# A change to a kernel

A Trainium2 kernel in raw Bass. Each change is traced through the code before it is run; then its result is given, and at the end why.

## The inputs

From the reference program:

~~~python
D_MODEL = 1024
BATCH = 1
SEQ = 512
DEPTH = 1
N_MEM = 256
EPS = 1e-6
D_RNN = D_MODEL
LRU_BLOCKS = 8
LRU_BLOCK = D_RNN // LRU_BLOCKS
LRU_C = 8.0
CONV_W = 4
FOX_HEADS = 8
FOX_HEAD_DIM = D_MODEL // FOX_HEADS
D_FOX = FOX_HEADS * FOX_HEAD_DIM
Q_BLOCK = 128
MEM_HEADS = 4
MEM_HEAD_DIM = D_MODEL // MEM_HEADS
D_MEMATT = MEM_HEADS * MEM_HEAD_DIM
N_BRANCH = 3
D_FF = 4 * D_MODEL
OFF_LRU = 0
OFF_Q = OFF_LRU + D_RNN
OFF_K = OFF_Q + D_FOX
OFF_V = OFF_K + D_FOX
OFF_MQ = OFF_V + D_FOX
OFF_GATE = OFF_MQ + D_MEMATT
OFF_F = OFF_GATE + N_BRANCH * D_MODEL
N_IN = OFF_F + FOX_HEADS
kernel_name = 'hybrid_rglru_fox_memory_block'
_drawn_inputs = setup_inputs
def setup_inputs(seed: int = 0) -> dict:
    key = jax.random.key(seed)
    ks = jax.random.split(key, 26)
    f32 = jnp.float32
    def nrm(k, shape, fan_in):
        return jax.random.normal(k, shape, f32) * (fan_in ** -0.5)
    def gain(k):
        return 1.0 + 0.02 * jax.random.normal(k, (DEPTH, D_MODEL), f32)
    def small(k, shape):
        return 0.01 * jax.random.normal(k, shape, f32)
    a_c = jax.random.uniform(ks[8], (DEPTH, D_RNN), f32, minval=0.9, maxval=0.999)
    a0 = a_c ** (1.0 / LRU_C)
    lru_lambda = jnp.log(a0) - jnp.log1p(-a0)
    return {
        'x': jax.random.normal(ks[0], (BATCH, SEQ, D_MODEL), f32),
        'mem': jax.random.normal(ks[1], (BATCH, N_MEM, D_MODEL), f32),
        'g_mix_pre': gain(ks[2]),
        'w_in': nrm(ks[3], (DEPTH, D_MODEL, N_IN), D_MODEL),
        'conv_w': nrm(ks[4], (DEPTH, CONV_W, D_RNN), CONV_W),
        'conv_b': small(ks[5], (DEPTH, D_RNN)),
        'w_r': nrm(ks[6], (DEPTH, LRU_BLOCKS, LRU_BLOCK, LRU_BLOCK), LRU_BLOCK),
        'b_r': small(ks[7], (DEPTH, LRU_BLOCKS, LRU_BLOCK)),
        'w_i': nrm(ks[9], (DEPTH, LRU_BLOCKS, LRU_BLOCK, LRU_BLOCK), LRU_BLOCK),
        'b_i': small(ks[10], (DEPTH, LRU_BLOCKS, LRU_BLOCK)),
        'lru_lambda': lru_lambda,
        'b_f': jax.random.uniform(ks[11], (DEPTH, FOX_HEADS), f32, minval=1.0, maxval=6.0),
        'g_mem': gain(ks[12]),
        'w_mem_kv': nrm(ks[13], (DEPTH, D_MODEL, 2 * D_MEMATT), D_MODEL),
        'b_gate': small(ks[14], (DEPTH, N_BRANCH, D_MODEL)),
        'w_pa': nrm(ks[15], (DEPTH, D_RNN, D_MODEL), D_RNN),
        'w_pb': nrm(ks[16], (DEPTH, D_FOX, D_MODEL), D_FOX),
        'w_pc': nrm(ks[17], (DEPTH, D_MEMATT, D_MODEL), D_MEMATT),
        'w_o': nrm(ks[18], (DEPTH, D_MODEL, D_MODEL), D_MODEL),
        'g_mix_post': gain(ks[19]),
        'g_mlp_pre': gain(ks[20]),
        'w_up': nrm(ks[21], (DEPTH, D_MODEL, D_FF), D_MODEL),
        'w_down': nrm(ks[22], (DEPTH, D_FF, D_MODEL), D_FF),
        'g_mlp_post': gain(ks[23]),
    }
def setup_inputs(seed=0):
    import zlib
    import numpy as np
    out = dict(_drawn_inputs(seed))
    spreads = {}
    factors = {'g_mix_pre': 3.254,
     'b_r': 64.0,
     'b_i': 64.0,
     'g_mem': 8.0,
     'b_gate': 24.585,
     'g_mix_post': 10.343,
     'g_mlp_pre': 43.203,
     'g_mlp_post': 61.891,
     'conv_b': 8.0}
    for name, (base, spread) in spreads.items():
        noise = np.random.default_rng([zlib.crc32(name.encode()), seed]).standard_normal(out[name].shape)
        drawn = base * np.exp(spread * noise) if base else spread * noise
        out[name] = __import__('jax').numpy.asarray(drawn.astype(out[name].dtype))
    for name, factor in factors.items():
        out[name] = (out[name] * factor).astype(out[name].dtype)
    return out
~~~

## The kernel

This version passes the check below. Parts that the changes do not touch are left out, as marked.

~~~python
from contextlib import ExitStack
import numpy as np
import concourse.bass as bass
from concourse import mybir
F32 = mybir.dt.float32
F32R = mybir.dt.float32r
ALU = mybir.AluOpType
ACT = mybir.ActivationFunctionType
AX = mybir.AxisListType
P = 128
T = 512
NT = T // P
D = 1024
KD = D // P
NM = 256
MT = NM // P
# ... lines 17 to 33 left out
SLOTS = 4
# ... lines 35 to 48 left out
        self.base, self.uses, self.first = {}, {}, {}
        n, use, last = 0, [0] * SLOTS, [None] * SLOTS
# ... lines 51 to 69 left out
    def before(self, phase, i, s):
        slots = PHASES[phase][0]
        size = len(slots)
        slot = slots[s % size]
        for back in range(s - 1, -1, -1):
            if slots[back % size] == slot:
                return i * size + (self.base[phase] + back + 1)
        earlier = self.first[phase][slot]
        if isinstance(i, int) and i == 0:
            return None if earlier is None else self.base[phase] + earlier + 1
        wrapped = s - 1
        while slots[wrapped % size] != slot:
            wrapped -= 1
        if earlier is not None:
            wrapped = max(wrapped, earlier)
        return i * size + (self.base[phase] + wrapped + 1)
# ... lines 86 to 92 left out
        self.eng, self.sem, self.n, self.i, self.per = eng, sem, 0, None, 0
# ... lines 94 to 97 left out
    def enter(self, i, per, first=0):
        self.n -= per * first
        self.i, self.per, self.start = i, per, self.n
    def leave(self, end):
        assert self.n - self.start == self.per, (self.n - self.start, self.per)
        self.n = self.start + self.per * end
        self.i = None
def block_program(nc, x, mem, g_mix_pre, w_in, conv_w, conv_b, w_r, b_r, w_i, b_i, lru_lambda,
# ... lines 106 to 110 left out
    with ctx:
# ... lines 112 to 116 left out
        def sem(name):
            return ctx.enter_context(nc.semaphore(name))
# ... lines 119 to 122 left out
        yc = at("yc", Y0, [2, KD, T], F32R)
        ya = at("ya", Y1, [2, KD, T], F32R)
        yb = at("yb", Y0, [2, KD, T], F32R)
# ... lines 126 to 134 left out
        mem_k = at("mem_k", Y1 + 16, [2, KD, NM], F32R)
# ... lines 136 to 160 left out
        prod = at("prod", E + 16, [2, T])
# ... lines 162 to 168 stand in the diff
        c_all = at("c_all", TMP + 12, [2, T])
        h1 = at("h1", TMP, [NT, D])
        g_post_all = at("g_post_all", E, [D])
        g_pre2_all = at("g_pre2_all", E + 4, [D])
        g_post2_all = at("g_post2_all", E + 8, [D])
        normed = at("normed", E + 12, [2, D])
        square_out2 = at("square_out2", E + 20, [D])
        square_out4 = at("square_out4", Y0 + 16, [D])
        u2 = at("u2", Y0, [NT, D])
        u2T = at("u2T", UT, [2, KD, T], F32R)
# ... lines 179 to 181 left out
        down_sum = at("down_sum", MG, [NT, D])
        ident = at("ident", CONST, [P])
# ... lines 184 to 187 left out
        stat = at("stat", CONST + 2.875, [4, 8])
# ... lines 189 to 191 left out
        ps = ctx.enter_context(nc.psum_tensor("ps", [P, 8, T], F32))
        c_dram = nc.dram_tensor("c_scratch", [2, FOX_HEADS, T], F32, kind="Internal").ap()
        slot_loaded = [sem(f"slot_loaded{s}") for s in range(SLOTS)]
        hi_done, lo_done, unit_used = sem("hi_done"), sem("lo_done"), sem("unit_used")
# ... lines 196 to 201 left out
        norm_sum, norm_var, norm_std = sem("norm_sum"), sem("norm_var"), sem("norm_std")
# ... lines 203 to 214 left out
        yc_done, yc_hi, yc_lo = sem("yc_done"), sem("yc_hi"), sem("yc_lo")
# ... lines 216 to 226 left out
        v_copied, vt_done, vt_hi, vt_lo = (
            sem("v_copied"), sem("vt_done"), sem("vt_hi"), sem("vt_lo"))
        fs_done, fs_read, fs_min, fs_exp, fs_p = (
            sem("fs_done"), sem("fs_read"), sem("fs_min"), sem("fs_exp"), sem("fs_p"))
        ft_done, ft_hi, ft_lo = sem("ft_done"), sem("ft_hi"), sem("ft_lo")
        yb_done, yb_hi, yb_lo = sem("yb_done"), sem("yb_hi"), sem("yb_lo")
# ... lines 233 to 239 stand in the diff
        u2_turned, u2_hi, pair_free = sem("u2_turned"), sem("u2_hi"), sem("pair_free")
# ... lines 241 to 243 left out
            sem("down_done"))
# ... lines 245 to 254 stand in the diff
        proj_v = {"a": w_pa.rearrange("o (k p) n -> p (o k) n", p=P),
# ... lines 256 to 263 left out
        def _(sp):
            def cols(view, start):
                return view[:, :, bass.ds(start, P)]
            def load(phase, i, s, src):
                slot = units.slot(phase, s)
                used = units.before(phase, i, s)
                if used is not None:
                    sp.wait_ge(lo_done, used)
                dst = raw[:, slot]
# ... lines 273 to 290 left out
            def lru_loads(i):
                load("lru", i, 0, cols(w_in_v, i * P))
                load("lru", i, 1, cols(w_in_v, i * P + GATE_OFF["c"]))
# ... lines 294 to 300 stand in the diff
            with sp.Fori(1, KD) as i:
                lru_loads(i)
                sp.wait_ge(wri_lo, i)
                for g in range(2):
                    sp.dma_start(w_ri_raw[:, g], wri_v[g][:, bass.ds(i, 1)]).then_inc(wri_landed, 16)
# ... lines 306 to 319 left out
            with sp.Fori(1, 5) as n:
                i = From1(n)
                for s in range(8):
                    load("mlp", i, s, cols(w_up_v, i * D + s * P))
# ... lines 324 to 330 stand in the diff
        def _(pool):
            link = Chain(pool, pool_link)
            link(nc.gpsimd.memset(ident[:], 0.0))
# ... lines 334 to 372 left out
            with pool.Fori(0, FOX_HEADS // 2 - 1) as i:
                for n in range(2):
                    pool.wait_ge(fs_min, i * 8 + 4 * (n + 1))
                    pool.dma_start(c_all[:, n], c_dram[1, bass.ds(i * 2 + (n + 2), 1)].partition_broadcast(P)[:, 0]).then_inc(c_landed[n], 16)
            pool.wait_ge(yb_lo, FOX_HEADS)
            for g, dst in ((g_mix_post, g_post_all), (g_mlp_pre, g_pre2_all), (g_mlp_post, g_post2_all)):
                pool.dma_start(dst[:], g.partition_broadcast(P)[:, 0]).then_inc(gains2_landed, 16)
            pool.dma_start(h1[:], x_v).then_inc(x2_landed, 16)
# ... lines 381 to 389 stand in the diff
            def split(phase, i, s):
                slot = units.slot(phase, s)
                act.wait_ge(slot_loaded[slot], units.loaded(phase, i, s))
                used = units.before(phase, i, s)
                if used is not None:
                    act.wait_ge(unit_used, used)
                A(ring[:, slot, 0], raw[:, slot], ACT.Copy).then_inc(hi_done, 1)
            def evac(ready, value, dst, src, done):
                act.wait_ge(ready, value)
                A(dst, src, ACT.Copy).then_inc(done, 1)
            nc.scalar.preload_act_table(ACT.Sqrt)
            act.wait_ge(mem_landed[0], 16)
            A(square_out[:], mem_in[:, 0], ACT.Square, accum_out=stat[:, 0, 0:1]).then_inc(norm_sum, 1)
# ... lines 403 to 410 stand in the diff
                split("mem_k", 0, m + 2)
                evac(unit_used, units.count("mem_k", 0, m), mem_k[:, 0, m], ps[:, 4 + m % 4, 0:NM], mem_k_hi)
# ... lines 413 to 448 left out
            def query(s):
# ... lines 450 to 458 left out
            def mem_turned(n):
                for j in range(MT):
                    evac(mt_done, 2 * n + j + 1, mem_pT[n % 2][:, 0, j], ps[:, 6 + j], mt_hi)
            def mem_out(n):
# ... lines 463 to 474 stand in the diff
                A(z_pad[:, CONV_W - 1:CONV_W - 1 + T], ps[:, 0], ACT.Copy).then_inc(z_copied, 1)
                act.wait_ge(wri_landed, i * 32 + 32)
                A(w_ri[:, 0], w_ri_raw[:], ACT.Copy).then_inc(wri_hi, 1)
                if not first:
                    lru_out(i - 1)
                split("lru", i, 3)
                act.wait_ge(xc_ready, i + 1)
                A(xcT[:, 0], xc[:], ACT.Copy).then_inc(xc_hi, 1)
                act.wait_ge(unit_used, units.count("lru", i, 1))
                A(gate[:, 0], ps[:, 1], ACT.Sigmoid, bias=col[:, BG + 2, one]).then_inc(gate_ready, 1)
                split("lru", i, 4)
                act.wait_ge(ri_done, i * 2 + 1)
                A(l_r[:], ps[:, 2], ACT.Sigmoid, bias=col[:, BR, one]).then_inc(lru_r, 1)
                act.wait_ge(lru_r, i + 1)
# ... lines 489 to 508 stand in the diff
                          bias=col[:, BG + "abc".index(b), bass.ds(i * 2 + s, 1)]).then_inc(gate_ready, 1)
                    for s in range(2):
                        split(phase, i, s + 4)
# ... lines 512 to 517 stand in the diff
                def scores(n):
                    for t in range(NT):
                        act.wait_ge(fs_done, i * 8 + 4 * n + t + 1)
                        A(fox_p[:, n, ROW[t]:ROW[t + 1]], ps[:, 2 + t, 0:(t + 1) * P], ACT.Identity,
                          bias=col[:, NQ + t, bass.ds(i * 2 + n, 1)], scale=-FOX_SCALE).then_inc(fs_read, 1)
                def exps(n):
                    for t in range(NT):
                        act.wait_ge(fs_min, i * 8 + 4 * n + t + 1)
                        p = fox_p[:, n, ROW[t]:ROW[t + 1]]
# ... lines 527 to 535 stand in the diff
                for s in range(4):
                    split("fox", i, s + 2)
                    evac(unit_used, units.count("fox", i, s), qk[:, s, 0], ps[:, s % 2], qk_hi)
                scores(0)
                exps(0)
# ... lines 541 to 555 stand in the diff
            def norm_after(t):
                act.wait_ge(*((wo_done, t + 1) if t < NT - 1 else (unit_used, units.count("w_o", 0, KD - 1))))
                A(square_out2[:], ps[:, 2 * t:2 * t + 2].rearrange("p b n -> p (b n)"), ACT.Square,
                  accum_out=stat[:, 0, t:t + 1]).then_inc(n2_sum, 1)
# ... lines 560 to 566 stand in the diff
            def u2_turn(t):
# ... lines 568 to 589 stand in the diff
                    act.wait_ge(n4_sum, t)
                A(square_out2[:], down_sum[:, t], ACT.Square, accum_out=stat[:, 0, t:t + 1]).then_inc(n4_sum, 1)
                act.wait_ge(n4_var, t + 1)
                A(stat[:, 2, t:t + 1], stat[:, 1, t:t + 1], ACT.Sqrt).then_inc(n4_std, 1)
        @block.vector
        def _(dve):
            V = nc.vector
            link = Chain(dve, dve_link)
            def split(phase, i, s):
                slot = units.slot(phase, s)
                dve.wait_ge(hi_done, units.count(phase, i, s))
                V.tensor_tensor(ring[:, slot, 1], raw[:, slot], ring[:, slot, 0].bitcast(F32),
                                ALU.subtract).then_inc(lo_done, 1)
            def evac(hi_sem, value, dst, src, hi, done):
                dve.wait_ge(hi_sem, value)
                V.tensor_tensor(dst, src, hi.bitcast(F32), ALU.subtract).then_inc(done, 1)
# ... lines 606 to 615 left out
            def variance(sums, value, lo, hi, done):
                dve.wait_ge(sums, value)
                V.tensor_scalar(stat[:, 1, lo:hi], stat[:, 0, lo:hi], 1.0 / D, EPS, ALU.mult, ALU.add).then_inc(done, 1)
# ... lines 619 to 641 stand in the diff
            V.tensor_copy(maskR[:], mask[:]).then_inc(consts_rounded, 1)
# ... lines 643 to 694 left out
            def mem_softmax(n):
                mem_max(n)
                mem_norm(n)
            def mem_turned(n):
                for j in range(MT):
                    evac(mt_hi, 2 * n + j + 1, mem_pT[n % 2][:, 1, j], ps[:, 6 + j], mem_pT[n % 2][:, 0, j], mt_lo)
            def mem_out(n):
                for f in range(2):
                    evac(yc_hi, 2 * n + f + 1, yc[:, 1, 2 * n + f], ps[:, MO_BANK[n] + f], yc[:, 0, 2 * n + f], yc_lo)
            def forget_sums(_):
                dve.wait_ge(f_soft, 1)
# ... lines 706 to 718 stand in the diff
                for w in range(1, CONV_W):
                    ins = V.scalar_tensor_tensor(out=xc[:], in0=z_pad[:, w:w + T], scalar=col[:, CW + w, one],
                                                 in1=xc[:], op0=ALU.mult, op1=ALU.add)
                    if w < CONV_W - 1:
                        link(ins)
                    else:
                        ins.then_inc(xc_ready, 1)
                dve.wait_ge(wri_hi, i + 1)
                V.tensor_tensor(w_ri[:, 1], w_ri_raw[:], w_ri[:, 0].bitcast(F32), ALU.subtract).then_inc(wri_lo, 1)
                evac(xc_hi, i + 1, xcT[:, 1], xc[:], xcT[:, 0], xc_lo)
                if not first:
                    lru_out(i - 1)
                split("lru", i, 3)
                split("lru", i, 4)
                if first:
                    dve.wait_ge(c_stored, 32)
                dve.wait_ge(gate_ready, i + 1)
                dve.wait_ge(unit_used, units.count("lru", i, 2))
                V.tensor_tensor(merged[:, one], gate[:, 0:1], ps[:, 4:5], ALU.mult).then_inc(merged_done, 1)
                dve.wait_ge(lru_tanh, i + 1)
                link(V.tensor_scalar_add(l_a[:], l_t[:], 1.0))
                link(V.reciprocal(l_m[:], l_a[:]))
# ... lines 741 to 763 stand in the diff
                        split(phase, i, s + 4)
                        dve.wait_ge(gate_ready, i * 2 + (BEFORE[b] + s + 1))
                        dve.wait_ge(unit_used, units.count(phase, i, 2 + s))
                        link(V.tensor_tensor(prod[:, s], gate[:, s], ps[:, banks[2 + s]], ALU.mult))
# ... lines 768 to 773 stand in the diff
                link.enter(i, 2)
                def mins(n):
                    dve.wait_ge(c_landed[n], i * 16 + 16)
                    for t in range(NT):
                        dve.wait_ge(fs_read, i * 8 + 4 * n + t + 1)
# ... lines 779 to 783 left out
                def norm(n):
                    dve.wait_ge(fs_exp, i * 8 + 4 * n + 4)
                    link(V.reciprocal(rows[:, 4 * n + 3], rows[:, 4 * n + 2]))
                    for t in range(NT):
# ... lines 788 to 797 stand in the diff
                def out_b(n, bank):
                    one = bass.ds(i * 2 + n, 1)
                    evac(yb_hi, i * 2 + n + 1, yb[:, 1, one], ps[:, bank:bank + 1], yb[:, 0, one], yb_lo)
                for s in range(4):
                    split("fox", i, s + 2)
                    evac(qk_hi, i * 4 + s + 1, qk[:, s, 1], ps[:, s % 2], qk[:, s, 0], qk_lo)
                mins(0)
# ... lines 805 to 818 stand in the diff
                split("w_o", 0, s + 2)
            dve.wait_ge(gains2_landed, 48)
            def norm_after(t):
                variance(n2_sum, t + 1, t, t + 1, n2_var)
                rstd(n2_std, t + 1, t, t + 1)
                if t >= 2:
                    dve.wait_ge(h1_ready, t - 1)
# ... lines 826 to 831 stand in the diff
                V.scalar_tensor_tensor(out=u2[:, t], in0=h1[:, t], scalar=stat[:, 3, 4 + t:5 + t],
                                       in1=g_pre2_all[:], op0=ALU.mult, op1=ALU.mult).then_inc(u2_ready, 1)
            def u2_turn(t):
                evac(u2_hi, t + 1, u2T[:, 1, :, t * P:(t + 1) * P],
# ... lines 836 to 848 stand in the diff
                    evac(up_hi, i * 8 + s + 1, actT[:, 1, s], relu2[:, s % 2], actT[:, 0, s], act_ready)
                for s in range(8, 15):
                    if not (final and s == 14):
                        split("mlp", i, s + 2)
                for t in range(NT):
                    if t == NT - 1 and not final:
                        split("mlp", i, 17)
                    if t < NT - 1:
                        dve.wait_ge(down_done, i * (NT - 1) + t + 1)
                    else:
                        dve.wait_ge(unit_used, units.count("mlp", i, 15))
                    V.tensor_tensor(down_sum[:, t], down_sum[:, t],
                                    ps[:, 2 * t:2 * t + 2].rearrange("p b n -> p (b n)"),
                                    ALU.add).then_inc(n4_in if final else pair_free, 1)
# ... lines 863 to 875 stand in the diff
                nc.tensor.matmul(dst, lhs(0), rhs(0), start=start, stop=False)
                nc.tensor.matmul(dst, lhs(0), rhs(1), start=False, stop=False)
# ... lines 878 to 890 stand in the diff
                                               src[:, k * P:(k + 1) * P], ident[:])
                return last
# ... lines 893 to 943 left out
            def mem_turn(n):
                pe.wait_ge(ms_p, 4 * n + 4)
                for j in range(MT):
                    if n:
                        pe.wait_ge(mt_lo, 2 * n - 1 + j)
                    for t in range(NT):
                        last = nc.tensor.transpose(ps[:, 6 + j, t * P:(t + 1) * P],
                                                   mem_p[:, n % 2, t, j * P:(j + 1) * P], ident[:])
                    last.then_inc(mt_done, 1)
            def mem_outputs(n):
# ... lines 954 to 956 left out
                for f in range(2):
                    for j in range(MT):
                        last = product(ps[:, MO_BANK[n] + f],
                                       lambda w: mem_v[:, w, j, n * NM + f * P:n * NM + (f + 1) * P],
                                       lambda w: mem_pT[n % 2][:, w, j], j == 0, j == MT - 1)
                    last.then_inc(yc_done, 1)
            def lru_in(s, i=0):
                columns("lru", i, s, ps[:, s], from_u)
# ... lines 965 to 971 stand in the diff
                    product(ps[:, 2 + n], lambda w: w_ri[:, w, n], lambda w: xcT[:, w], True, True).then_inc(ri_done, 1)
            for step in MEM_ORDER:
# ... lines 974 to 980 stand in the diff
                lru_in(1, i)
# ... lines 982 to 993 left out
            with pe.Fori(0, FOX_HEADS // 2) as i:
                def project(s, bank):
                    columns("fox", i, s, ps[:, bank], from_u)
                def scores(n):
                    for t in range(NT):
                        if n:
                            pe.wait_ge(fs_read, i * 8 + t + 1)
                        dst = ps[:, 2 + t, 0:(t + 1) * P]
# ... lines 1002 to 1005 left out
                def turn_v(n, bank):
                    pe.wait_ge(v_copied, i * 2 + n + 1)
                    for j in range(NT):
                        last = nc.tensor.transpose(ps[:, bank, j * P:(j + 1) * P], v_f[:, j * P:(j + 1) * P], ident[:])
# ... lines 1010 to 1028 stand in the diff
                pe.wait_ge(qk_lo, i * 4 + 1)
                project(2, 0)
                pe.wait_ge(qk_lo, i * 4 + 2)
                project(3, 1)
                scores(0)
                pe.wait_ge(qk_lo, i * 4 + 3)
# ... lines 1035 to 1047 stand in the diff
                    slot = units.slot(phase, s0 + k)
                    if k == 0:
                        before_tile(t)
                    for h in range(2):
                        last = product(ps[:, 2 * t + h], lambda w: left(w, k, t),
                                       lambda w: ring[:, slot, w, h * T:(h + 1) * T], k == 0, k == n_k - 1)
                    return last
                for k in range(n_k - LATE):
                    before_unit(k)
                    unit_ready(phase, i, s0 + k)
                    for t in range(NT):
                        last = tile(k, t)
                    last.then_inc(unit_used, 1)
                for t in range(NT):
                    for k in range(n_k - LATE, n_k):
# ... lines 1063 to 1065 left out
                        last = tile(k, t)
# ... lines 1067 to 1070 left out
            def bank_evacuated(t):
                if t == 2:
                    pe.wait_ge(gate_ready, 3 * KD)
                if t == 3:
# ... lines 1075 to 1091 stand in the diff
def kernel(**inputs):
    import concourse.bacc as bacc
# ... lines 1094 to 1104 left out
~~~

## The check

Each version is built for the chip and then run in the instruction-level simulator with its race detector on. The run must end, and the outputs must be finite and agree with the reference within bounds. A version can fail by a data race, a semaphore race, a deadlock, NaN or inf, wrong values, a read of memory that it has not written, or a refusal by the build. The simulator fills memory that was never written with NaN and refuses most reads of bytes that still belong to an earlier tile.

## Change 1, to the kernel above

~~~diff
--- before.py
+++ after.py
@@ -162,7 +162,9 @@
         qk = at("qk", Y1, [4, 2, T], F32R)
         v_h = at("v_h", Y1 + 16, [2, 2, NT, P], F32R)
         ROW = [P * t * (t + 1) // 2 for t in range(NT + 1)]
-        COL = [P * (NT * j - j * (j - 1) // 2) for j in range(NT + 1)]
+        TURNS = ((0,), (1, 3), (2,))
+        TURN_START = (0, NT * P, 2 * NT * P, ROW[NT])
+        TURN_BANK = ((6, 7, 0), (4, 5, 7))
         fox_pT = at("fox_pT", E, [2, 2, ROW[NT]], F32R)
         fox_p = at("fox_p", TMP, [2, ROW[NT]])
         v_f = at("v_f", TMP + 10, [T])
@@ -233,7 +235,7 @@
         c_landed = [sem("c_landed_a"), sem("c_landed_b")]
         gains2_landed, x2_landed = sem("gains2_landed"), sem("x2_landed")
         wo_done = sem("wo_done")
-        n2_ready = sem("n2_ready")
+        n2_ready, n4_ready, h1_last, y_last = sem("n2_ready"), sem("n4_ready"), sem("h1_last"), sem("y_last")
         n2_sum, n2_var, n2_std, h1_ready, n3_sum, n3_var, n3_std, u2_ready = (
             sem("n2_sum"), sem("n2_var"), sem("n2_std"), sem("h1_ready"), sem("n3_sum"),
             sem("n3_var"), sem("n3_std"), sem("u2_ready"))
@@ -245,10 +247,10 @@
         n4_in, n4_sum, n4_var, n4_std, y_ready, stored = (
             sem("n4_in"), sem("n4_sum"), sem("n4_var"), sem("n4_std"), sem("y_ready"), sem("stored"))
         block = ctx.enter_context(nc.Block())
-        MEM_ORDER = "q0 q1 q2 s0 q3 q4 s1 q5 t0 q6 o0 q7 s2 t1 s3 o1 t2 l0 o2 t3 l1 o3".split()
-        MEM_ORDER_EVAC = "q0 q1 q2 q3 s0 q4 q5 s1 t0 q6 o0 q7 f0 s2 t1 o1 s3 t2 o2 t3 o3".split()
-        MS_BANK, MO_BANK = (2, 4, 2, 4), (2, 0, 2, 4)
-        NORM_ORDER = "a0 a1 b0 a2 b1 c0 a3 b2 c1 w b3 c2 c3".split()
+        MEM_ORDER = "q0 q1 q2 s0 q3 q4 s1 q5 t0 q6 o0 t1 q7 s2 o1 s3 t2 l0 t3 o2 l1 o3".split()
+        MEM_ORDER_EVAC = "q0 q1 q2 q3 s0 q4 q5 s1 t0 q6 o0 t1 q7 f0 s2 o1 s3 t2 t3 o2 w0 o3".split()
+        MS_BANK, MO_BANK = (2, 4, 2, 4), (2, 0, 2, 6)
+        NORM_ORDER = "a0 a1 b0 a2 b1 a3 c0 b2 c1 w1 w2 b3 c2 c3".split()
         w_in_v = w_in.rearrange("o (k p) n -> p (o k) n", p=P)
         w_kv_v = w_mem_kv.rearrange("o (k p) n -> p (o k) n", p=P)
         w_up_v = w_up.rearrange("o (k p) n -> p (o k) n", p=P)
@@ -294,7 +296,6 @@
                 load("lru", i, 2, cols(proj_v["c"], i * P))
             wri_v = [w.rearrange("o h i j -> i (o h) j") for w in (w_r, w_i)]
             lru_loads(0)
-            sp.wait_ge(yc_lo, KD)
             sp.wait_ge(f_soft, 1)
             for g in range(2):
                 sp.dma_start(w_ri_raw[:, g], wri_v[g][:, 0]).then_inc(wri_landed, 16)
@@ -324,7 +325,7 @@
                 for s in range(8):
                     load("mlp", i, 8 + s, w_down_v[:, bass.ds(i * KD + s, 1)])
             for t in range(NT):
-                sp.wait_ge(y_ready, t + 1)
+                sp.wait_ge(*((y_ready, t + 1) if t < NT - 1 else (y_last, 1)))
                 sp.dma_start(out_v[:, t], down_sum[:, t]).then_inc(stored, 16)
             sp.wait_ge(stored, 16 * NT)
         @block.gpsimd
@@ -381,9 +382,12 @@
             pool.wait_ge(mg_lo, KD)
             nc.gpsimd.memset(down_sum[:], 0.0).then_inc(sums_zeroed, 1)
             pool.wait_ge(x2_landed, 16)
-            for t in range(NT):
+            for t in range(NT - 1):
                 pool.wait_ge(n2_ready, t + 1)
                 G.tensor_tensor(h1[:, t], h1[:, t], normed[:, t % 2], ALU.add).then_inc(h1_ready, 1)
+            for t in range(NT - 1):
+                pool.wait_ge(n4_ready, t + 1)
+                G.tensor_tensor(down_sum[:, t], down_sum[:, t], h1[:, t], ALU.add).then_inc(y_ready, 1)
         @block.scalar
         def _(act):
             A = nc.scalar.activation
@@ -403,8 +407,8 @@
             for t in range(MT):
                 act.wait_ge(norm_var, t + 1)
                 A(stat[:, 2, t:t + 1], stat[:, 1, t:t + 1], ACT.Sqrt).then_inc(norm_std, 1)
+            for t in range(MT):
                 split("mem_k", 0, t)
-            for t in range(MT):
                 evac(turned, t + 1, memT[:, 0, :, t * P:(t + 1) * P],
                      ps[:, 2 * t:2 * t + 2].rearrange("p b (k n) -> p (b k) n", n=P), turned_hi)
             for m in range(KD):
@@ -463,12 +467,13 @@
                 for f in range(2):
                     evac(yc_done, 2 * n + f + 1, yc[:, 0, 2 * n + f], ps[:, MO_BANK[n] + f], yc_hi)
             for step in MEM_ORDER_EVAC:
-                if step[0] != "f":
+                if step[0] == "w":
+                    split("lru", 0, 2)
+                elif step[0] != "f":
                     {"q": query, "s": mem_exp, "t": mem_turned, "o": mem_out}[step[0]](int(step[1]))
-            split("lru", 0, 2)
             def lru_out(i):
                 evac(lru_h, i + 1, ya[:, 0, bass.ds(i, 1)], l_h[:].rearrange("p (o t) -> p o t", o=1), ya_hi)
-            def lru(i, first, last):
+            def lru(i, first):
                 one = bass.ds(i, 1)
                 nc.scalar.preload_act_table(ACT.Sigmoid)
                 act.wait_ge(unit_used, units.count("lru", i, 0))
@@ -489,20 +494,19 @@
                 A(l_t[:], l_r[:], ACT.Tanh, scale=col[:, SP, one]).then_inc(lru_tanh, 1)
                 act.wait_ge(ri_done, i * 2 + 2)
                 A(l_i[:], ps[:, 3], ACT.Sigmoid, bias=col[:, BI, one]).then_inc(lru_i, 1)
-                if not last:
-                    split("lru", i, 5)
+                split("lru", i, 5)
                 act.wait_ge(lru_tanh, i + 1)
                 A(l_r[:], l_t[:], ACT.Sqrt, scale=4.0).then_inc(lru_sqrt, 1)
-            lru(0, True, False)
-            with act.Fori(1, KD - 1) as i:
-                lru(i, False, False)
-            lru(KD - 1, False, True)
+            lru(0, True)
+            with act.Fori(1, KD) as i:
+                lru(i, False)
             lru_out(KD - 1)
             def merge(phase, b, banks, last):
-                with act.Fori(0, KD // 2) as i:
+                def body(i, first):
                     nc.scalar.preload_act_table(ACT.Sigmoid)
                     for s in range(2):
-                        split(phase, i, s + 2)
+                        if not (first and s == 0):
+                            split(phase, i, s + 2)
                         act.wait_ge(unit_used, units.count(phase, i, s))
                         act.wait_ge(merged_done, i * 2 + BEFORE[b])
                         A(gate[:, s], ps[:, banks[s]], ACT.Sigmoid,
@@ -512,6 +516,9 @@
                         if last:
                             one = bass.ds(i * 2 + s, 1)
                             evac(merged_done, i * 2 + (BEFORE[b] + s + 1), mgT[:, 0, one], merged[:, one], mg_hi)
+                body(0, not last)
+                with act.Fori(1, KD // 2) as i:
+                    body(i, False)
             merge("merge_a", "a", (5, 6, 7, 4), False)
             act.wait_ge(c_cols_landed, 16 * NT)
             with act.Fori(0, FOX_HEADS // 2) as i:
@@ -527,9 +534,10 @@
                         A(p, p, ACT.Exp, bias=rows[:, 4 * n, t:t + 1], scale=-1.0,
                           accum_out=rows[:, 4 * n + 2, t:t + 1]).then_inc(fs_exp, 1)
                 def turned_p(n):
-                    for j in range(NT):
-                        evac(ft_done, i * 8 + 4 * n + j + 1, fox_pT[:, n, 0, COL[j]:COL[j + 1]],
-                             ps[:, 6 + j % 2, 0:(NT - j) * P], ft_hi)
+                    for g in range(3):
+                        c = slice(TURN_START[g], TURN_START[g + 1])
+                        evac(ft_done, i * 6 + 3 * n + g + 1, fox_pT[:, n, 0, c],
+                             ps[:, TURN_BANK[n][g], 0:c.stop - c.start], ft_hi)
                 def value(n, bank):
                     act.wait_ge(unit_used, units.count("fox", i, 4 + n))
                     A(v_f[:], ps[:, bank], ACT.Copy).then_inc(v_copied, 1)
@@ -541,15 +549,15 @@
                 split("fox", i, 6)
                 value(0, 0)
                 scores(1)
+                turned_p(0)
                 evac(vt_done, i * 2 + 1, v_h[:, 0, 0], ps[:, 1].rearrange("p (j n) -> p j n", n=P), vt_hi)
-                turned_p(0)
                 exps(1)
                 split("fox", i, 7)
-                value(1, 0)
+                value(1, 2)
                 turned_p(1)
-                evac(yb_done, i * 2 + 1, yb[:, 0, bass.ds(i * 2, 1)], ps[:, 2:3], yb_hi)
                 evac(vt_done, i * 2 + 2, v_h[:, 1, 0], ps[:, 1].rearrange("p (j n) -> p j n", n=P), vt_hi)
-                evac(yb_done, i * 2 + 2, yb[:, 0, bass.ds(i * 2 + 1, 1)], ps[:, 3:4], yb_hi)
+                evac(yb_done, i * 2 + 1, yb[:, 0, bass.ds(i * 2, 1)], ps[:, 3:4], yb_hi)
+                evac(yb_done, i * 2 + 2, yb[:, 0, bass.ds(i * 2 + 1, 1)], ps[:, 6:7], yb_hi)
             merge("merge_b", "b", (4, 5, 6, 7), True)
             for s in range(KD - 1):
                 split("w_o", 0, s + 2)
@@ -560,7 +568,7 @@
                 act.wait_ge(n2_var, t + 1)
                 A(stat[:, 2, t:t + 1], stat[:, 1, t:t + 1], ACT.Sqrt).then_inc(n2_std, 1)
             def norm_before(t):
-                act.wait_ge(h1_ready, t + 1)
+                act.wait_ge(*((h1_ready, t + 1) if t < NT - 1 else (h1_last, 1)))
                 A(square_out4[:], h1[:, t], ACT.Square, accum_out=stat[:, 0, 4 + t:5 + t]).then_inc(n3_sum, 1)
                 act.wait_ge(n3_var, t + 1)
                 A(stat[:, 2, 4 + t:5 + t], stat[:, 1, 4 + t:5 + t], ACT.Sqrt).then_inc(n3_std, 1)
@@ -568,22 +576,22 @@
                 evac(u2_turned, t + 1, u2T[:, 0, :, t * P:(t + 1) * P],
                      ps[:, 2 * t:2 * t + 2].rearrange("p b (k n) -> p (b k) n", n=P), u2_hi)
             for step in NORM_ORDER:
-                if step == "w":
-                    split("w_o", 0, KD + 1)
-                else:
-                    {"a": norm_after, "b": norm_before, "c": u2_turn}[step[0]](int(step[1]))
-            def mlp(i, final):
+                {"a": norm_after, "b": norm_before, "c": u2_turn,
+                 "w": lambda s: split("mlp", 0, s)}[step[0]](int(step[1]))
+            def mlp(i, first, final):
                 for s in range(8):
-                    split("mlp", i, s + 2)
+                    if not (first and s == 0):
+                        split("mlp", i, s + 2)
                     act.wait_ge(unit_used, units.count("mlp", i, s))
                     A(relu[:, s % 2], ps[:, s], ACT.Relu).then_inc(up_relu, 1)
                     evac(up_sq, i * 8 + s + 1, actT[:, 0, s], relu2[:, s % 2], up_hi)
                 for s in range(8, 16):
                     if not (final and s >= 14):
                         split("mlp", i, s + 2)
-            with act.Fori(0, 3) as i:
-                mlp(i, False)
-            mlp(3, True)
+            mlp(0, True, False)
+            with act.Fori(1, 3) as i:
+                mlp(i, False, False)
+            mlp(3, False, True)
             for t in range(NT):
                 act.wait_ge(n4_in, t + 1)
                 if t:
@@ -619,23 +627,22 @@
             def rstd(stds, value, lo, hi):
                 dve.wait_ge(stds, value)
                 link(V.reciprocal(stat[:, 3, lo:hi], stat[:, 2, lo:hi]))
+            variance(norm_sum, 1, 0, 1, norm_var)
             dve.wait_ge(mem_landed[1], 16)
             V.tensor_tensor_reduce(out=square_out3[:], in0=mem_in[:, 1], in1=mem_in[:, 1], scale=1.0, scalar=0.0,
                                    op0=ALU.mult, op1=ALU.add, accum_out=stat[:, 0, 1:2]).then_inc(dve_sum, 1)
-            variance(norm_sum, 1, 0, 1, norm_var)
             variance(dve_sum, 1, 1, 2, norm_var)
             dve.wait_ge(g_mem_landed, 16)
             for t in range(MT):
                 rstd(norm_std, t + 1, t, t + 1)
                 V.scalar_tensor_tensor(out=mem_in[:, t], in0=mem_in[:, t], scalar=stat[:, 3, t:t + 1],
                                        in1=g_mem_all[:], op0=ALU.mult, op1=ALU.mult).then_inc(normed_ready, 1)
-            split("mem_k", 0, 0)
-            split("mem_k", 0, 1)
             def turned_to(dst, n, t, bank):
                 evac(turned_hi, n + 1, dst[:, 1, :, t * P:(t + 1) * P],
                      ps[:, bank:bank + 2].rearrange("p b (k n) -> p (b k) n", n=P),
                      dst[:, 0, :, t * P:(t + 1) * P], turned_lo)
             for t in range(MT):
+                split("mem_k", 0, t)
                 turned_to(memT, t, t, 2 * t)
             dve.wait_ge(consts_ready, 2)
             V.tensor_copy(identR[:], ident[:]).then_inc(consts_rounded, 1)
@@ -706,13 +713,12 @@
                 link(V.tensor_tensor_scan(f_neg_c[q], f_ones[q], f_z[q], 0.0, ALU.mult, ALU.add))
                 V.tensor_scalar(f_c[q], f_neg_c[q], -1.0, None, ALU.mult).then_inc(f_c_ready, 1)
             for step in MEM_ORDER_EVAC:
-                {"q": query, "s": mem_softmax, "t": mem_turned, "o": mem_out, "f": forget_sums}[step[0]](int(step[1]))
+                {"w": lambda _: split("lru", 0, 2), "q": query, "s": mem_softmax, "t": mem_turned, "o": mem_out, "f": forget_sums}[step[0]](int(step[1]))
             link(V.memset(z_pad[:, 0:CONV_W - 1], 0.0))
-            split("lru", 0, 2)
             def lru_out(i):
                 one = bass.ds(i, 1)
                 evac(ya_hi, i + 1, ya[:, 1, one], l_h[:].rearrange("p (o t) -> p o t", o=1), ya[:, 0, one], ya_lo)
-            def lru(i, first, last):
+            def lru(i, first):
                 one = bass.ds(i, 1)
                 dve.wait_ge(z_copied, i + 1)
                 link(V.tensor_scalar(xc[:], z_pad[:, 0:T], col[:, CW, one], col[:, CB, one], ALU.mult, ALU.add))
@@ -741,23 +747,21 @@
                 V.tensor_scalar(l_a[:], l_m[:], 2.0, -1.0, ALU.mult, ALU.add)
                 dve.wait_ge(lru_i, i + 1)
                 link(V.tensor_tensor(l_i[:], l_i[:], xc[:], ALU.mult))
-                if not last:
-                    split("lru", i, 5)
+                split("lru", i, 5)
                 link(V.tensor_tensor(l_i[:], l_i[:], l_m[:], ALU.mult))
                 dve.wait_ge(lru_sqrt, i + 1)
                 link(V.tensor_tensor(l_i[:], l_i[:], l_r[:], ALU.mult))
                 V.tensor_tensor_scan(l_h[:], l_a[:], l_i[:], 0.0, ALU.mult, ALU.add).then_inc(lru_h, 1)
-            lru(0, True, False)
-            with dve.Fori(1, KD - 1) as i:
+            lru(0, True)
+            with dve.Fori(1, KD) as i:
                 link.enter(i, 8, 1)
-                lru(i, False, False)
-            link.leave(KD - 1)
-            lru(KD - 1, False, True)
+                lru(i, False)
+            link.leave(KD)
             lru_out(KD - 1)
             def merge(phase, b, banks, last):
-                with dve.Fori(0, KD // 2) as i:
-                    link.enter(i, 2)
-                    split(phase, i, 2)
+                def body(i, first):
+                    if not first:
+                        split(phase, i, 2)
                     split(phase, i, 3)
                     for s in range(2):
                         one = bass.ds(i * 2 + s, 1)
@@ -768,6 +772,10 @@
                         V.tensor_tensor(merged[:, one], merged[:, one], prod[:, s:s + 1], ALU.add).then_inc(merged_done, 1)
                         if last:
                             evac(mg_hi, i * 2 + s + 1, mgT[:, 1, one], merged[:, one], mgT[:, 0, one], mg_lo)
+                body(0, not last)
+                with dve.Fori(1, KD // 2) as i:
+                    link.enter(i, 2, 1)
+                    body(i, False)
                 link.leave(KD // 2)
             merge("merge_a", "a", (5, 6, 7, 4), False)
             with dve.Fori(0, FOX_HEADS // 2) as i:
@@ -788,10 +796,10 @@
                         p = fox_p[:, n, ROW[t]:ROW[t + 1]]
                         V.tensor_scalar(p, p, rows[:, 4 * n + 3, t:t + 1], None, ALU.mult).then_inc(fs_p, 1)
                 def turned_p(n):
-                    for j in range(NT):
-                        c = slice(COL[j], COL[j + 1])
-                        evac(ft_hi, i * 8 + 4 * n + j + 1, fox_pT[:, n, 1, c], ps[:, 6 + j % 2, 0:(NT - j) * P],
-                             fox_pT[:, n, 0, c], ft_lo)
+                    for g in range(3):
+                        c = slice(TURN_START[g], TURN_START[g + 1])
+                        evac(ft_hi, i * 6 + 3 * n + g + 1, fox_pT[:, n, 1, c],
+                             ps[:, TURN_BANK[n][g], 0:c.stop - c.start], fox_pT[:, n, 0, c], ft_lo)
                 def value(n, bank):
                     evac(vt_hi, i * 2 + n + 1, v_h[:, n, 1], ps[:, bank].rearrange("p (j n) -> p j n", n=P),
                          v_h[:, n, 0], vt_lo)
@@ -805,14 +813,14 @@
                 norm(0)
                 split("fox", i, 6)
                 mins(1)
+                turned_p(0)
                 value(0, 1)
-                turned_p(0)
                 norm(1)
                 split("fox", i, 7)
                 turned_p(1)
-                out_b(0, 2)
                 value(1, 1)
-                out_b(1, 3)
+                out_b(0, 3)
+                out_b(1, 6)
             link.leave(FOX_HEADS // 2)
             merge("merge_b", "b", (4, 5, 6, 7), True)
             for s in range(KD - 1):
@@ -826,6 +834,9 @@
                 V.scalar_tensor_tensor(out=normed[:, t % 2], in0=ps[:, 2 * t:2 * t + 2].rearrange("p b n -> p (b n)"),
                                        scalar=stat[:, 3, t:t + 1], in1=g_post_all[:],
                                        op0=ALU.mult, op1=ALU.mult).then_inc(n2_ready, 1)
+                if t == NT - 1:
+                    dve.wait_ge(n2_ready, NT)
+                    V.tensor_tensor(h1[:, t], h1[:, t], normed[:, t % 2], ALU.add).then_inc(h1_last, 1)
             def norm_before(t):
                 variance(n3_sum, t + 1, 4 + t, 5 + t, n3_var)
                 rstd(n3_std, t + 1, 4 + t, 5 + t)
@@ -836,13 +847,12 @@
                      ps[:, 2 * t:2 * t + 2].rearrange("p b (k n) -> p (b k) n", n=P),
                      u2T[:, 0, :, t * P:(t + 1) * P], pair_free)
             for step in NORM_ORDER:
-                if step == "w":
-                    split("w_o", 0, KD + 1)
-                else:
-                    {"a": norm_after, "b": norm_before, "c": u2_turn}[step[0]](int(step[1]))
-            def mlp(i, final):
+                {"a": norm_after, "b": norm_before, "c": u2_turn,
+                 "w": lambda s: split("mlp", 0, s)}[step[0]](int(step[1]))
+            def mlp(i, first, final):
                 for s in range(8):
-                    split("mlp", i, s + 2)
+                    if not (first and s == 0):
+                        split("mlp", i, s + 2)
                     dve.wait_ge(up_relu, i * 8 + s + 1)
                     V.scalar_tensor_tensor(out=relu2[:, s % 2], in0=ps[:, s], scalar=0.0, in1=relu[:, s % 2],
                                            op0=ALU.max, op1=ALU.mult).then_inc(up_sq, 1)
@@ -863,13 +873,16 @@
                     if final:
                         variance(n4_sum, t + 1, t, t + 1, n4_var)
                         rstd(n4_std, t + 1, t, t + 1)
-                        link(V.scalar_tensor_tensor(out=down_sum[:, t], in0=down_sum[:, t], scalar=stat[:, 3, t:t + 1],
-                                                    in1=g_post2_all[:], op0=ALU.mult, op1=ALU.mult))
-                        V.tensor_tensor(down_sum[:, t], down_sum[:, t], h1[:, t], ALU.add).then_inc(y_ready, 1)
+                        V.scalar_tensor_tensor(out=down_sum[:, t], in0=down_sum[:, t], scalar=stat[:, 3, t:t + 1],
+                                               in1=g_post2_all[:], op0=ALU.mult, op1=ALU.mult).then_inc(n4_ready, 1)
+                        if t == NT - 1:
+                            dve.wait_ge(n4_ready, NT)
+                            V.tensor_tensor(down_sum[:, t], down_sum[:, t], h1[:, t], ALU.add).then_inc(y_last, 1)
             dve.wait_ge(sums_zeroed, 1)
-            with dve.Fori(0, 3) as i:
-                mlp(i, False)
-            mlp(3, True)
+            mlp(0, True, False)
+            with dve.Fori(1, 3) as i:
+                mlp(i, False, False)
+            mlp(3, False, True)
         @block.tensor
         def _(pe):
             def product(dst, lhs, rhs, start, stop):
@@ -878,13 +891,16 @@
                 return nc.tensor.matmul(dst, lhs(1), rhs(0), start=False, stop=stop)
             def unit_ready(phase, i, s):
                 pe.wait_ge(lo_done, units.count(phase, i, s))
-            def columns(phase, i, s, dst, moving):
+            def columns(phase, i, s, dst, moving, before=None, used=True):
                 unit_ready(phase, i, s)
                 slot = units.slot(phase, s)
                 for k in range(KD):
+                    if before is not None:
+                        before(k)
                     last = product(dst, lambda h: ring[:, slot, h, k * P:(k + 1) * P],
                                    lambda h: moving(h, k), k == 0, k == KD - 1)
-                last.then_inc(unit_used, 1)
+                if used:
+                    last.then_inc(unit_used, 1)
             def turn(t, src, bank):
                 for k in range(KD):
                     last = nc.tensor.transpose(ps[:, bank + k // 4, (k % 4) * P:(k % 4 + 1) * P],
@@ -965,7 +981,8 @@
             def lru_rest(i):
                 if not (isinstance(i, int) and i == 0):
                     pe.wait_ge(merged_done, i)
-                columns("lru", i, 2, ps[:, 4], lambda h, k: yc[:, h, k])
+                columns("lru", i, 2, ps[:, 4], lambda h, k: yc[:, h, k],
+                        (lambda k: pe.wait_ge(yc_lo, k + 1)) if isinstance(i, int) else None)
                 pe.wait_ge(xc_lo, i + 1)
                 pe.wait_ge(wri_lo, i + 1)
                 for n in range(2):
@@ -974,7 +991,6 @@
                 if step == "l0":
                     pe.wait_ge(yc_lo, 4)
                 {"q": query, "s": mem_scores, "t": mem_turn, "o": mem_outputs, "l": lru_in}[step[0]](int(step[1]))
-            pe.wait_ge(yc_lo, KD)
             lru_rest(0)
             with pe.Fori(1, KD) as i:
                 lru_in(0, i)
@@ -1010,19 +1026,28 @@
                     last.then_inc(vt_done, 1)
                 def turn_p(n):
                     pe.wait_ge(fs_p, i * 8 + 4 * n + 4)
-                    for j in range(NT):
-                        if j >= 2 or n:
-                            pe.wait_ge(ft_lo, i * 8 + 4 * n + j - 1)
-                        for t in range(j, NT):
-                            last = nc.tensor.transpose(ps[:, 6 + j % 2, (t - j) * P:(t - j + 1) * P],
-                                                       fox_p[:, n, ROW[t] + j * P:ROW[t] + (j + 1) * P], ident[:])
+                    for g, keys in enumerate(TURNS):
+                        if n == 0 and g == 2:
+                            pe.wait_ge(v_copied, i * 2 + 1)
+                        if n == 1 and g == 2:
+                            pe.wait_ge(ft_lo, i * 6 + 2)
+                        at_col = 0
+                        for j in keys:
+                            for t in range(j, NT):
+                                last = nc.tensor.transpose(ps[:, TURN_BANK[n][g], at_col:at_col + P],
+                                                           fox_p[:, n, ROW[t] + j * P:ROW[t] + (j + 1) * P], ident[:])
+                                at_col += P
                         last.then_inc(ft_done, 1)
                 def outputs(n, bank):
                     pe.wait_ge(vt_lo, i * 2 + n + 1)
-                    for j in range(NT):
-                        pe.wait_ge(ft_lo, i * 8 + 4 * n + j + 1)
-                        last = product(ps[:, bank, j * P:T], lambda w: v_h[:, n, w, j],
-                                       lambda w: fox_pT[:, n, w, COL[j]:COL[j + 1]], j == 0, j == NT - 1)
+                    for g, keys in enumerate(TURNS):
+                        pe.wait_ge(ft_lo, i * 6 + 3 * n + g + 1)
+                        at_col = TURN_START[g]
+                        for j in keys:
+                            c = slice(at_col, at_col + (NT - j) * P)
+                            last = product(ps[:, bank, j * P:T], lambda w: v_h[:, n, w, j],
+                                           lambda w: fox_pT[:, n, w, c], g == 0, g == len(TURNS) - 1)
+                            at_col = c.stop
                     last.then_inc(yb_done, 1)
                 project(0, 0)
                 project(1, 1)
@@ -1035,13 +1060,15 @@
                 project(4, 0)
                 pe.wait_ge(qk_lo, i * 4 + 4)
                 scores(1)
+                turn_p(0)
                 turn_v(0, 1)
-                turn_p(0)
-                project(5, 0)
+                pe.wait_ge(fs_read, i * 8 + 5)
+                project(5, 2)
                 turn_p(1)
-                outputs(0, 2)
+                pe.wait_ge(vt_lo, i * 2 + 1)
                 turn_v(1, 1)
-                outputs(1, 3)
+                outputs(0, 3)
+                outputs(1, 6)
             merge("merge_b", "b", (4, 5, 6, 7), yb, yb_lo, FOX_HEADS)
             def rows_units(phase, i, s0, left, n_k, tile_done, before_unit, before_tile):
                 def tile(k, t):
@@ -1075,17 +1102,35 @@
                     pe.wait_ge(mg_lo, KD)
             rows_units("w_o", 0, 0, lambda w, k, t: mgT[:, w, k, t * P:(t + 1) * P], KD, wo_done,
                        lambda k: pe.wait_ge(mg_lo, k + 1), bank_evacuated)
-            for t in range(NT):
-                pe.wait_ge(u2_ready, t + 1)
-                turn(t, u2[:, t], 2 * t).then_inc(u2_turned, 1)
-            pe.wait_ge(pair_free, NT)
-            with pe.Fori(0, 4) as i:
-                for s in range(8):
-                    pe.wait_ge(pair_free, i * 4 + s // 2 + 1)
-                    columns("mlp", i, s, ps[:, s], lambda h, k: u2T[:, h, k])
+            def up(i, s, c=slice(0, T), used=True):
+                columns("mlp", i, s, ps[:, s, c], lambda h, k: u2T[:, h, k, c], used=used)
+            def down(i):
                 rows_units("mlp", i, 8, lambda w, k, t: actT[:, w, k, t * P:(t + 1) * P], 8, down_done,
                            lambda k: pe.wait_ge(act_ready, i * 8 + k + 1),
                            lambda t: pe.wait_ge(act_ready, i * 8 + 2 * t + 2))
+            def turn_u2(t):
+                pe.wait_ge(u2_ready, t + 1)
+                turn(t, u2[:, t], 2 * t).then_inc(u2_turned, 1)
+            HALF = (slice(0, T // 2), slice(T // 2, T))
+            turn_u2(0)
+            turn_u2(1)
+            pe.wait_ge(pair_free, 2)
+            up(0, 0, HALF[0], used=False)
+            turn_u2(2)
+            up(0, 1, HALF[0], used=False)
+            turn_u2(3)
+            up(0, 2, HALF[0], used=False)
+            pe.wait_ge(pair_free, NT)
+            for s in range(3):
+                up(0, s, HALF[1])
+            for s in range(3, 8):
+                up(0, s)
+            down(0)
+            with pe.Fori(1, 4) as i:
+                for s in range(8):
+                    pe.wait_ge(pair_free, i * 4 + s // 2 + 1)
+                    up(i, s)
+                down(i)
 _INS = ["x", "mem", "g_mix_pre", "w_in", "conv_w", "conv_b", "w_r", "b_r", "w_i", "b_i", "lru_lambda", "b_f",
         "g_mem", "w_mem_kv", "b_gate", "w_pa", "w_pb", "w_pc", "w_o", "g_mix_post", "g_mlp_pre", "w_up",
         "w_down", "g_mlp_post"]
~~~

### Trace

1. Hunks in order.
   - `COL` is replaced by `TURNS`, `TURN_START`, `TURN_BANK`.
   - New semaphores `n4_ready`, `h1_last`, `y_last`.
   - `MEM_ORDER`, `MEM_ORDER_EVAC`, `MO_BANK` (o3 moves to bank 6) and `NORM_ORDER` change.
   - SP drops its `yc_lo` wait before `w_ri_raw`, and stores row 3 on `y_last`.
   - Pool adds h1 for t=0..2 and the final residual for t=0..2.
   - ACT and DVE interleave the first `mem_k` splits, move the `lru` unit 2 split before o3, split `lru` unit 5 in the last trip too, and peel merge and mlp.
   - The fox part changes turn groups and banks (value 1 in bank 2, outputs in 3 and 6).
   - DVE takes row 3 of both residual adds.
   - PE gets per-k `yc_lo` waits, new fox waits, and half-width first `up` products.

2. fox_pT columns. Group 0 is j=0 with 4 tiles, columns 0 to 512. Group 1 is j=1 (3 tiles) and j=3 (1 tile), 512 to 1024. Group 2 is j=2 (2 tiles), 1024 to 1280 = `ROW[4]`. `outputs` walks the same starts with `at_col = c.stop`. Group 0 writes all 512 columns with start, so later products accumulate. Each transpose group is at most 512 fp32, one bank.

3. Fox banks, head 0. Turns go to 6, 7, 0. Bank 0 last held project(4), and `pe.wait_ge(v_copied, i * 2 + 1)` follows its only reader. Banks 6 and 7 of the previous trip are covered because DVE evacuates them before this trip's `fs_p`. `turn_v(0, 1)` comes after `qk_lo` i*4+4.

4. Fox banks, head 1. project(5) in bank 2 waits `fs_read` i*8+5, the read of scores(1) t=0. Banks 4 and 5 are covered by `fs_p` i*8+8, which depends on all score reads. Bank 7 waits `ft_lo` i*6+2, head 0's group 1. Output bank 3 is covered by the same `fs_p`, and bank 6 by `ft_lo` i*6+1. Next trip, bank 0 was released by the `ft_lo` i*6+3 wait in outputs(0).

5. Does v_f get overwritten early? ACT runs `evac(vt_done, i * 2 + 1, ...)` before `value(1, 2)`, so the transposes of head 0 are finished. Cycle check: ACT runs scores(1), turned_p(0), vt, exps(1), split 7; DVE runs norm(0), split 6, mins(1), turned_p(0), value, norm(1), split 7; PE runs scores(1), turn_p(0), turn_v(0), project(5). Each wait names earlier work, so no cycle.

6. LRU and merge peel. Unit `lru` 7,5 is numerically merge_a's unit 2: count 7*3+6 against the next base plus 3. Its slot equality lies in the omitted phase table. Both splitters skip that unit only in merge_a's body(0), so hi and lo counts stay paired. Links: lru has 3+2+3 = 8, matching `enter(i, 8, 1)`; merge body(0) makes 2, then enter subtracts 2 and `leave(4)` ends at start+8.

7. Norm tail. For t=3 DVE waits `h1_ready` 2 before overwriting normed[1], and that count also follows Pool's `x2_landed` wait, so h1[3] has arrived. `dve.wait_ge(n2_ready, NT)` orders the same-engine read, the wait that the Trainium skill's Vector engine page calls for. ACT's b3 waits `h1_last`; b2 needs `h1_ready` 3, which Pool reaches.

8. Final rows. Pool adds after `n4_ready` t+1, SP stores t=0..2 on `y_ready`, and row 3 goes n4_ready=4, add, `y_last`. Each semaphore has one incrementing engine. Pool touches SBUF only.

9. Half-width up. PE waits `pair_free` 2, so u2T columns 0:256 and banks 0 to 3 are free. up(0,0), (0,1), (0,2) use banks 0, 1, 2; the turns of t=2 and t=3 use 4 to 7. Does the second half's start destroy the first half? By the Trainium skill's PSUM page, first_mm clears bits and leaves data, and the first half is a finished group. `unit_used` rises only on the second half, before ACT reads. The splits w1 and w2 come after c1 and before c2, so PE obtains units 1 and 2 without needing c2. In mlp(0), unit 2 is skipped once by each splitter. Later, trip 1 waits `pair_free` 5 upward, which mlp(0) supplies.

10. Startup. ACT: sqrt 0, sqrt 1, split 0, evac 0, split 1, evac 1; DVE pairs them. `variance(norm_sum, 1, ...)` needs only ACT's first square. No cycle.

11. Memory order. o3 uses banks 6 and 7, last held by t3, whose transposed result is o3's own operand. lru unit 2 writes bank 4, where s3's reads ended before t3 through `ms_p` 16. yc_lo reaches 8 in the k loop before banks 2 and 3 take the r and i products. The w0 split precedes o3 on both engines; PE's l1 precedes o3 too.

12. o1 now precedes s3 and t1 now precedes q7. o1 writes banks 0 and 1. If queries use those banks, does bank 1 still await q7's evacuation? Formerly s3, and DVE's q7-before-t1 order, gave that; now t1's `mt_lo` 4 comes before q7 on DVE. The three opening lines of `mem_outputs` and the query banks are left out; a wait there may close this. No printed line proves an overlap, so it remains open risk.

13. SP's dropped `yc_lo` wait leaves `f_soft` before the w_ri_raw load. The address of w_ri_raw is left out, so no overlap with memory-attention buffers is established.

14. The printed code shows no certain fault. The riskiest new access visible is up(0,0) on bank 0 and u2T's first half, closed by `pe.wait_ge(pair_free, 2)`. The remaining doubt is a possible race in step 12 or 13. The forecast is a pass, with a data race the likeliest alternative.

Verdict before the run: it passes the check (chance of passing: 66 in 100).

### Result

The version passed the check.

## Why change 1 passed

A near version deadlocked:

~~~text
DeadlockException: Deadlock detected!
simulate(): machine quiescent with 9 timeline(s) still parked — deadlock:
  The program has branches, so an instruction said to be still to come may never run.
  Core 0: PE is stuck at I-3913 (EventSemaphore, just before kernel.py:889): xc_lo (Sem162) is 7 and must be >= 8. Everything found on this core that adds to it has run; DVE I-2205 (TensorTensor, kernel.py:613) is the last in program order.
  Core 0: ACT is stuck at I-987 (Activation, kernel.py:487): xc_ready (Sem160) is 7 and must be >= 8. Everything found on this core that adds to it has run; DVE I-2195 (TensorScalarPtr, kernel.py:726) is the last in program order.
[cut]
~~~

From that version to this one:

~~~diff
--- before.py
+++ after.py
@@ -754,5 +754,5 @@
                 V.tensor_tensor_scan(l_h[:], l_a[:], l_i[:], 0.0, ALU.mult, ALU.add).then_inc(lru_h, 1)
             lru(0, True)
-            with dve.Fori(1, KD - 1) as i:
+            with dve.Fori(1, KD) as i:
                 link.enter(i, 8, 1)
                 lru(i, False)
~~~

The easiest place to break was the peeled `lru` loop on DVE. The change drops the separate `lru(KD - 1, False, True)` on both engines, so the loops must supply trip 7. `lru(0, True)` plus `with dve.Fori(1, KD) as i:` gives 1 + 7 = 8 trips, which match ACT's `with act.Fori(1, KD) as i:` and PE's `with pe.Fori(1, KD) as i:`.

The near version keeps `dve.Fori(1, KD - 1)`: 1 + 6 = 7 trips. Each trip increments `xc_ready` once and `xc_lo` once, so both stop at 7. ACT's trip 7 waits `act.wait_ge(xc_ready, i + 1)` = 8, and PE's waits `pe.wait_ge(xc_lo, i + 1)` = 8. The message names these two waits and says that every increment has run. DVE goes on to `lru_out(KD - 1)`, which needs `ya_hi` 8; ACT would give that only after its stuck trip. DVE's own park is not in the printed part of the message, so it is likely only.

The rule comes from the code: each wait for i + 1 needs as many producer trips as consumer trips. The link count also needs all eight trips: 8 links per trip and `link.leave(KD)` book 64.

The trace in hindsight. The outcome was forecast correctly, but step 6, the nearest to the fragile line, counted the links and the skipped unit and never compared trip numbers across DVE, ACT and PE. Its 3 + 2 + 3 = 8 links recount correctly, and the unit count 7*3+6 = 27 equals 24 + 3.



Steps 12 and 13 rested on left-out lines: the query banks, the start of `mem_outputs` and the address of `w_ri_raw`. Step 6's slot equality rested on the omitted phase table. The pass settles those race doubts for this simulator run only; a chip run is not run.

To carry over. When a peeled last trip is folded back into a loop, count peeled plus looped trips on each engine, and check that the producer's final semaphore value reaches the consumers' last wait.
